# Splitting the kernel's tail between TensorE and VectorE, with a half-by-half final norm and store

A Trainium2 kernel in raw Bass, reviewed for correctness before it was run.

## The reference

~~~python
import jax, jax.numpy as jnp
from jax import lax
import numpy as np
D_MODEL = 1024
BATCH = 1
SEQ = 256
DEPTH = 2
N_A_LAYERS = DEPTH // 2
N_B_LAYERS = DEPTH - N_A_LAYERS
CONV_WIDTH = 3
SB_HEADS = 16
SB_HEAD_DIM = D_MODEL // SB_HEADS
Q_BLOCK = 128
PEER_HEADS = 8
PEER_N_KEYS = 128
PEER_N_EXPERTS = PEER_N_KEYS * PEER_N_KEYS
PEER_KEY_DIM = 128
PEER_QUERY_DIM = 2 * PEER_KEY_DIM
PEER_TOPK = 16
TOKEN_CHUNK = 128
RMS_EPS = 1e-6
kernel_name = "yoco_shortconv_stickbreaking_peer"
def rmsnorm(x, g):
    xf = x.astype(jnp.float32)
    y = xf * lax.rsqrt(jnp.mean(xf * xf, axis=-1, keepdims=True) + RMS_EPS)
    return (y * g.astype(jnp.float32)).astype(x.dtype)
def short_conv_mixer(xn, w_in, conv_k, w_out):
    L = xn.shape[1]
    b_gate, c_gate, h = jnp.split(xn @ w_in, 3, axis=-1)
    u = c_gate * h
    up = jnp.pad(u, ((0, 0), (CONV_WIDTH - 1, 0), (0, 0)))
    conv = up[:, 0:L] * conv_k[0]
    for i in range(1, CONV_WIDTH):
        conv = conv + up[:, i:i + L] * conv_k[i]
    return (b_gate * conv) @ w_out
def stick_breaking_attention(q, k, v):
    B, S, H, Dh = q.shape
    nb = S // Q_BLOCK
    scale = Dh ** -0.5
    q_blocks = q.reshape(B, nb, Q_BLOCK, H, Dh).transpose(1, 0, 3, 2, 4)
    k_pos = jnp.arange(S)
    def one_block(args):
        q_blk, blk = args
        z = jnp.einsum('bhqd,bhkd->bhqk', q_blk, k).astype(jnp.float32) * scale
        q_pos = blk * Q_BLOCK + jnp.arange(Q_BLOCK)
        causal = k_pos[None, :] < q_pos[:, None]
        log_not = jnp.where(causal, jax.nn.log_sigmoid(-z), 0.0)
        after = lax.cumsum(log_not, axis=3, reverse=True) - log_not
        w = jnp.where(causal, jnp.exp(jax.nn.log_sigmoid(z) + after), 0.0)
        return jnp.einsum('bhqk,bhkd->bhqd', w.astype(v.dtype), v)
    out = lax.map(one_block, (q_blocks, jnp.arange(nb)))
    return out.transpose(1, 0, 3, 2, 4).reshape(B, S, H * Dh)
def peer_ffn(xn, w_query, subkeys, u_tbl, v_tbl):
    B, S, D = xn.shape
    tok = xn.reshape(-1, TOKEN_CHUNK, D)
    def one_chunk(xc):
        C = xc.shape[0]
        q = (xc @ w_query).reshape(C, PEER_HEADS, 2, PEER_KEY_DIM)
        s = jnp.einsum('chpd,hpnd->chpn', q, subkeys).astype(jnp.float32)
        s1, i1 = lax.top_k(s[:, :, 0], PEER_TOPK)
        s2, i2 = lax.top_k(s[:, :, 1], PEER_TOPK)
        cand = (s1[..., :, None] + s2[..., None, :]).reshape(C, PEER_HEADS, PEER_TOPK * PEER_TOPK)
        top_s, top_c = lax.top_k(cand, PEER_TOPK)
        idx = (jnp.take_along_axis(i1, top_c // PEER_TOPK, axis=-1) * PEER_N_KEYS
               + jnp.take_along_axis(i2, top_c % PEER_TOPK, axis=-1))
        gate = jax.nn.softmax(top_s, axis=-1)
        act = jax.nn.gelu(jnp.einsum('chkd,cd->chk', u_tbl[idx], xc).astype(jnp.float32), approximate=False)
        coef = (gate * act).astype(xc.dtype)
        return jnp.einsum('chk,chkd->cd', coef, v_tbl[idx])
    return lax.map(one_chunk, tok).reshape(B, S, D)
def setup_inputs(seed: int = 0) -> dict:
    key = jax.random.key(seed)
    ks = jax.random.split(key, 16)
    D = D_MODEL
    f32 = jnp.float32
    nrm = lambda k, shape, s: jax.random.normal(k, shape, f32) * s
    return {
        "x": nrm(ks[0], (BATCH, SEQ, D), 1.0),
        "norm_mix": 1.0 + nrm(ks[1], (DEPTH, D), 0.02),
        "norm_ffn": 1.0 + nrm(ks[2], (DEPTH, D), 0.02),
        "conv_w_in": nrm(ks[3], (N_A_LAYERS, D, 3 * D), D ** -0.5),
        "conv_kernel": nrm(ks[4], (N_A_LAYERS, CONV_WIDTH, D), CONV_WIDTH ** -0.5),
        "conv_w_out": nrm(ks[5], (N_A_LAYERS, D, D), D ** -0.5),
        "norm_kv": 1.0 + nrm(ks[6], (D,), 0.02),
        "w_kv": nrm(ks[7], (D, 2 * SB_HEADS * SB_HEAD_DIM), D ** -0.5),
        "attn_w_q": nrm(ks[8], (N_B_LAYERS, D, SB_HEADS * SB_HEAD_DIM), D ** -0.5),
        "attn_w_o": nrm(ks[9], (N_B_LAYERS, SB_HEADS * SB_HEAD_DIM, D), D ** -0.5),
        "peer_w_query": nrm(ks[10], (DEPTH, D, PEER_HEADS * PEER_QUERY_DIM), D ** -0.5),
        "peer_subkeys": nrm(ks[11], (DEPTH, PEER_HEADS, 2, PEER_N_KEYS, PEER_KEY_DIM), PEER_KEY_DIM ** -0.5),
        "peer_u": nrm(ks[12], (DEPTH, PEER_N_EXPERTS, D), D ** -0.5),
        "peer_v": nrm(ks[13], (DEPTH, PEER_N_EXPERTS, D), PEER_HEADS ** -0.5),
        "norm_final": 1.0 + nrm(ks[14], (D,), 0.02),
    }
def reference(x, norm_mix, norm_ffn, conv_w_in, conv_kernel, conv_w_out, norm_kv, w_kv,
              attn_w_q, attn_w_o, peer_w_query, peer_subkeys, peer_u, peer_v, norm_final):
    B, S, D = x.shape
    h = x
    k_shared = None
    v_shared = None
    for layer in range(DEPTH):
        xn = rmsnorm(h, norm_mix[layer])
        if layer < N_A_LAYERS:
            h = h + short_conv_mixer(xn, conv_w_in[layer], conv_kernel[layer], conv_w_out[layer])
        else:
            j = layer - N_A_LAYERS
            q = (xn @ attn_w_q[j]).reshape(B, S, SB_HEADS, SB_HEAD_DIM)
            h = h + stick_breaking_attention(q, k_shared, v_shared) @ attn_w_o[j]
        h = h + peer_ffn(rmsnorm(h, norm_ffn[layer]), peer_w_query[layer], peer_subkeys[layer],
                         peer_u[layer], peer_v[layer])
        if layer == N_A_LAYERS - 1:
            k_flat, v_flat = jnp.split(rmsnorm(h, norm_kv) @ w_kv, 2, axis=-1)
            k_shared = k_flat.reshape(B, S, SB_HEADS, SB_HEAD_DIM).transpose(0, 2, 1, 3)
            v_shared = v_flat.reshape(B, S, SB_HEADS, SB_HEAD_DIM).transpose(0, 2, 1, 3)
    return rmsnorm(h, norm_final)
_drawn_inputs = setup_inputs
def setup_inputs(seed=0):
    import zlib
    import numpy as np
    out = dict(_drawn_inputs(seed))
    spreads = {}
    factors = {'norm_kv': 3.89, 'norm_final': 2.877}
    for name, (base, spread) in spreads.items():
        noise = np.random.default_rng([zlib.crc32(name.encode()), seed]).standard_normal(out[name].shape)
        drawn = base * np.exp(spread * noise) if base else spread * noise
        out[name] = __import__('jax').numpy.asarray(drawn.astype(out[name].dtype))
    for name, factor in factors.items():
        out[name] = (out[name] * factor).astype(out[name].dtype)
    return out
~~~

## The kernel before

This version passed the check below.

Parts that the change does not touch are left out, as marked.

~~~python
from contextlib import ExitStack
import concourse.bass as bass
from concourse import mybir
F32 = mybir.dt.float32
U32 = mybir.dt.uint32
ALU = mybir.AluOpType
ACT = mybir.ActivationFunctionType
AX_X = mybir.AxisListType.X
P = 128
EPS = 1e-6
FOUND = -3.0e38
MASKED = -1.0e4
COLS = 256
W_RING = 3
W_KEPT = 4
U_SLOTS = 8
V_SLOTS = 8
GROUP = 8
def trunk(nc, x, norm_mix, norm_ffn, conv_w_in, conv_kernel, conv_w_out, norm_kv, w_kv,
          attn_w_q, attn_w_o, peer_w_query, peer_subkeys, peer_u, peer_v, norm_final, out):
    _, T, D = x.shape
    LAYERS, HEADS, _, KEYS, KD = peer_subkeys.shape
    EXPERTS = peer_u.shape[1]
    TAPS = conv_kernel.shape[1]
    CH = T // P
    KT = D // P
    TOPK = 16
    DH = 64
    PAIRS = D // (2 * DH)
    NH = CH * HEADS
    STEPS = LAYERS * NH
    GROUPS = TOPK // GROUP
    assert (CH, KEYS, KD, COLS) == (2, P, P, 2 * P) and GROUPS == 2 and D == PAIRS * P and KT == PAIRS
    W_EARLY = (U_SLOTS + V_SLOTS) // 2
    assert U_SLOTS == GROUP and V_SLOTS == GROUP and TAPS == 3 and LAYERS == 2
    NB = D // COLS
    BY_DVE = GROUP // 2
    SLOTS = HEADS * GROUPS
    fills, FILL = [], {}
    turn = {"block": [0, 1], "side": [2, 3]}
    def fill(by, bank, *name):
        if bank in turn:
            turn[bank].reverse()
            bank = turn[bank][1]
        FILL[name] = len(fills)
        fills.append((by, bank))
    PARTS = ((2, "act"), (1, "dve"), (0, "dve"))
    LATER = [1, 2, 3, 0]
    def fills_of_conv(c, j, parts=PARTS):
        for part, by in parts:
            fill(by, "block", "conv", c, j, part)
    def fills_of_query(layer, c, hd):
        fill("act", "block", "query", layer, c, hd)
        fill("act", "side", "score", layer, c, hd)
    fill("act", "side", "vectors")
    for j in range(NB):
        if j < CH:
            for half in range(2):
                fill("dve", "side", "turn", "mix0", j, half)
        fills_of_conv(0, j)
    EARLY = LATER[0]
# ... lines 62 to 75 left out
    AT_ONCE = (0, 2)
    ASKED = {2: (0, 3), 4: (0, 4), 5: (1, 0), 6: (0, 5), 7: (1, 1), 8: (0, 6), 9: (1, 2), 10: (0, 7),
             11: (1, 3), 13: (1, 4), 15: (1, 5)}
    LAST_ASKED = [(1, 6), (1, 7)]
    QUERY_SLOT = {asked: i % 2 for i, asked in enumerate([(0, 0), (0, 1), AT_ONCE] + [ASKED[t] for t in sorted(ASKED)] + LAST_ASKED)}
# ... lines 81 to 114 left out
    PAIRS_OF_HEADS = HEADS // 2
# ... lines 116 to 224 left out
    KEPT = W_RING + W_EARLY
    EARLY_SLOTS = [1, 2, 18, 17, 0, 3, 16, 4, 5, 6, 7, 8, 9, 11, 12, 13, 14, 15, 0, 1, 2, 11, 12, 13, 14]
# ... lines 227 to 239 left out
    NORM_ORDER = [("mix0", 0), ("mix0", 1), ("ffn0", 0), ("ffn0", 1), ("kv", 0), ("ffn1", 0), ("kv", 1), ("ffn1", 1),
                  ("final", 0), ("final", 1)]
    with ExitStack() as ctx:
        def sb(name, shape, dt=F32):
            return ctx.enter_context(nc.sbuf_tensor(name, shape, dt))
        def sem(name):
            return ctx.enter_context(nc.semaphore(name))
# ... lines 247 to 322 left out
        sums = ctx.enter_context(nc.psum_tensor("sums", [P, 2, 512], F32))
        xn_near = ctx.enter_context(nc.psum_tensor("xn_near", [P, 2, 512], F32))
        banks = ctx.enter_context(nc.psum_tensor("banks", [P, 4, 512], F32))
# ... lines 326 to 369 left out
        def wait_input(eng, norm, c):
# ... lines 371 to 378 left out
            elif (norm, c) == ("final", 1):
                eng.wait_ge(stream_ready, 1)
            else:
                eng.wait_ge(chunk_added, CH * (norm == "final") + c + 1)
        def wide(at, n):
            return at.rearrange("p k n -> p (k n)").rearrange("p (k n) -> p k n", n=n)
        def wait_freed(eng, m):
            by, n = freed_by[m]
            eng.wait_ge(half_done if by == "half" else bank_done, n + 1)
        def normed_count(norm, c):
            return NORM_ORDER.index((norm, c)) + 1
        @block.sync
        def _(sp):
            sp.dma_start(h[:, 0, :], x[0, 0:P, :]).then_inc(x_loaded[0], 16)
            sp.dma_start(vec_rows[0:2 * KT, :], norm_mix.rearrange("l (k p) -> (l k) p", p=P)).then_inc(vec_loaded, 16)
            sp.dma_start(vec_rows[2 * KT:3 * KT, :], norm_kv.rearrange("(k p) -> k p", p=P)).then_inc(vec_loaded, 16)
            sp.dma_start(vec_rows[6 * KT:7 * KT, :], norm_ffn[1].rearrange("(k p) -> k p", p=P)).then_inc(vec_loaded, 16)
            sp.dma_start(vec_rows[7 * KT:8 * KT, :], norm_final.rearrange("(k p) -> k p", p=P)).then_inc(vec_loaded, 16)
            sp.dma_start(vec_rows[8 * KT:9 * KT, :], norm_ffn[0].rearrange("(k p) -> k p", p=P)).then_inc(vec_loaded, 16)
            sp.dma_start(vec_rows[3 * KT:6 * KT, :], conv_kernel[0].rearrange("t (k p) -> (t k) p", p=P)).then_inc(vec_loaded, 16)
            for m, (w, rows, col) in enumerate(blocks):
                if m == 2:
                    sp.dma_start(h[:, 1, :], x[0, P:T, :]).then_inc(x_loaded[1], 16)
                before, _ = before_in_slot(m)
                if before is not None:
                    wait_freed(sp, before)
                at = w_place[w_slot[m]]
                if col is None:
                    sp.dma_start(at.rearrange("p k n -> p (k n)").rearrange("p (k n) -> p k n", n=KD),
                                 w.rearrange("h s n d -> n (h s) d")).then_inc(w_landed[w_slot[m]], 16)
                else:
                    k, count = (0, KT) if rows == KT else rows
                    n = KT * COLS // count
                    sp.dma_start(wide(at, n),
                                 w.rearrange("(k p) n -> p k n", p=P)[:, k:k + count, col:col + n]).then_inc(w_landed[w_slot[m]], 16)
            for c in range(CH):
                sp.wait_ge(normed, normed_count("final", c))
                sp.dma_start(out[0, c * P:(c + 1) * P, :], xn[:, :]).then_inc(stored, 16)
            sp.wait_ge(stored, 16 * CH)
        @block.gpsimd
        def _(pool):
            nc.gpsimd.memset(ident[:], 0.0).then_inc(consts, 1)
            nc.gpsimd.memset(keep[:], 1.0).then_inc(consts, 1)
            nc.gpsimd.memset(hide[:], 0.0).then_inc(consts, 1)
            nc.gpsimd.memset(later[:], -1.0).then_inc(consts, 1)
            nc.gpsimd.memset(minus1[:], -1.0).then_inc(consts, 1)
            nc.gpsimd.iota(iota[:], pattern=[[1, TOPK]], base=0, channel_multiplier=0).then_inc(consts, 1)
            pool.wait_ge(consts, 6)
            nc.gpsimd.affine_select(out=ident[:], in_=ident[:], compare_op=ALU.not_equal, fill=1.0, base=0,
                                    pattern=[[-1, P]], channel_multiplier=1).then_inc(consts, 1)
            nc.gpsimd.affine_select(out=keep[:], in_=keep[:], compare_op=ALU.is_gt, fill=0.0, base=0,
                                    pattern=[[1, P]], channel_multiplier=-1).then_inc(consts, 1)
            nc.gpsimd.affine_select(out=hide[:], in_=hide[:], compare_op=ALU.is_gt, fill=MASKED, base=0,
                                    pattern=[[1, P]], channel_multiplier=-1).then_inc(consts, 1)
            nc.gpsimd.affine_select(out=later[:], in_=later[:], compare_op=ALU.is_ge, fill=0.0, base=0,
                                    pattern=[[-1, P]], channel_multiplier=1).then_inc(consts, 1)
            u_table = peer_u.rearrange("l e d -> (l e) d")
            v_table = peer_v.rearrange("l e d -> (l e) d")
            def early_weights_used(row):
                held = [m for m in range(len(blocks)) if w_slot[m] == W_RING + row // 2]
# ... lines 439 to 441 left out
            def gather_pair(i):
                for b in range(2):
# ... lines 444 to 446 left out
                    for g in range(GROUPS):
                        for j in range(GROUP):
                            if not (isinstance(n, int) and n == 0 and g == 0):
                                pool.wait_ge(dot_done, GROUP * (GROUPS * n + g - 1) + j + 1)
                                pool.sem_inc(slot_clear, 1)
                            elif j % 2 == 0:
# ... lines 453 to 457 left out
                        for j in range(GROUP):
# ... lines 459 to 462 left out
                            else:
                                pool.wait_ge(v_used, TOPK * n + k - V_SLOTS + 1)
                                pool.sem_inc(slot_clear, 1)
                            pool.indirect_dma_start(
                                v_row[j], None, v_table,
                                bass.IndirectOffsetOnAxis(ap=expert[b][:, k:k + 1], axis=0)).then_inc(v_landed[j], 16)
            gather_pair(0)
            with pool.Fori(1, STEPS // 2) as i:
                gather_pair(i)
        @block.tensor
        def _(pe):
# ... lines 474 to 486 left out
            def open_bank(*name):
                n = FILL[name]
                before = [f for f in range(n) if fills[f][1] == fills[n][1]]
                if before:
                    pe.wait_ge(bank_read[fills[before[-1]][0]], nth(before[-1]))
                return banks[:, fills[n][1], :]
            def weights_of(*name):
                m = BLOCK[name]
                pe.wait_ge(w_landed[w_slot[m]], 16 * (before_in_slot(m)[1] + 1))
                return w_place[w_slot[m]]
            def to_features(bank, w, xt, tokens):
# ... lines 498 to 528 left out
            def score_pair(c, m):
                wait_read(pe, "queries", c, m)
                bank = take("scoring", c, m)
                for r in range(4):
# ... lines 533 to 553 left out
            def transpose_norm(norm, c):
                pe.wait_ge(normed, normed_count(norm, c))
                for half in range(2):
                    bank = take("turn", norm, c, half)
# ... lines 558 to 562 left out
                to_features(take("query", layer, c, hd), weights_of("query", layer, hd), xT[:, :, c * P:(c + 1) * P], P)
            def score(layer, c, hd):
                wait_read(pe, "query", layer, c, hd)
                bank = take("score", layer, c, hd)
                for p in range(2):
                    last = nc.tensor.matmul(bank[:, p * P:(p + 1) * P], queryT[:, query_slot(layer, c, hd), p, :],
                                            subT[:, 2 * hd + p, :], start=True, stop=True)
                last.then_inc(bank_done, 1)
            def combine(n, b, g, end=TOPK):
                first = isinstance(n, int) and n % HEADS == 0
                if g == 0 and first and n:
                    pe.wait_ge(chunk_added, n // HEADS)
                for k in range(g * GROUP, min(end, (g + 1) * GROUP)):
                    pe.wait_ge(diag_ready, TOPK * n + k + 1)
                    pe.wait_ge(v_landed[k % V_SLOTS], 16 * (GROUPS * n + g + 1))
                    for half in range(2):
                        last = nc.tensor.matmul(sums[:, half, :], diag[:, k % GROUP, :],
                                                v_row[k % V_SLOTS][:, half * 512:(half + 1) * 512],
                                                start=(first and k == 0), stop=(k == end - 1),
                                                skip_group_check=True)
                    last.then_inc(v_used, 1)
            def combine_pair(i):
                for b in range(2):
                    for g in range(GROUPS):
                        combine(2 * i + b, b, g)
            def transpose_subkeys(layer, quarters=range(2 * HEADS // 4)):
                raw = weights_of("subkeys", layer).rearrange("p k n -> p (k n)")
                for n in quarters:
                    bank = take("subkeys", layer, n)
                    for q in range(4):
                        r = 4 * n + q
                        last = nc.tensor.transpose(bank[:, q * P:(q + 1) * P], raw[:, r * KD:(r + 1) * KD], ident[:])
                    last.then_inc(bank_done, 1)
            def spread_half(bank, norm, half):
                for q in range(4):
                    r = norm * KT + 4 * half + q
                    last = nc.tensor.matmul(bank[:, q * P:(q + 1) * P], ident[0:9 * KT, r:r + 1].to_broadcast([9 * KT, P]),
                                            vec_rows[:, :], start=True, stop=True)
                return last
            def spread_gain(c):
                for half in range(2):
                    spread_half(take("gain", c, half), 6 + c, half).then_inc(bank_done, 1)
            def logits(c, j):
                for e in range(2):
# ... lines 607 to 615 left out
            def exponents(c, j):
                pe.wait_ge(soft_ready, NB * c + j + 1)
                for e in range(2):
                    bank, s = bank_of("z", c, j, e), notlog[:, e, :]
# ... lines 620 to 627 left out
            def heads_out(c, j):
                pe.wait_ge(weight_ready, NB * c + j + 1)
                bank = take("heads", c, j)
                for e in range(2):
# ... lines 632 to 640 left out
            def mixer_slot(c, t):
# ... lines 642 to 649 left out
                if t == 1:
                    wait_read(pe, "turn", "kv", c, 1)
                    if c == 0:
                        for asked in LAST_ASKED:
# ... lines 654 to 658 left out
                if t == 2:
                    wait_read(pe, "qry", c, 0)
                    logits(c, 0)
                    first_half(half_to_tokens, kvT, "values", c, 0)
# ... lines 663 to 669 left out
                if t == 4:
                    second_half(half_to_features, kvT, "keys", c)
                    heads_out(c, 0)
                    wait_read(pe, "qry", c, 1)
                    logits(c, 1)
                if t == 5:
                    first_half(half_to_features, mixT, "qrys", c)
                    second_half(half_to_features, mixT, "qrys", c)
                if t == 6:
                    first_half(half_to_tokens, kvT, "values", c, 1)
                    heads_out(c, 1)
                    wait_read(pe, "qrys", c)
                    logits(c, 2)
                if t == 7:
                    second_half(half_to_tokens, kvT, "values", c, 1)
                if t == 8:
                    if c == 0:
                        transpose_subkeys(1, [0])
                    else:
                        query_pair(0, 3)
                    wait_read(pe, "values", c, 1)
                    heads_out(c, 2)
                    logits(c, 3)
# ... lines 693 to 697 left out
                if t == 10:
                    if c == 0:
                        transpose_subkeys(1, [3])
                    heads_out(c, 3)
                    wait_read(pe, "heads", c, 2)
                    out_block(c, 0)
                    out_block(c, 1)
                if t == 11:
                    wait_read(pe, "heads", c, 3)
                    out_block(c, 2)
                    out_block(c, 3)
                    if c == 0:
                        spread_gain(c)
                if t == 12:
                    transpose_norm("ffn1", c)
                    wait_read(pe, "turn", "ffn1", c, 1)
                    query_pair(c, 0)
                if t == 13:
# ... lines 716 to 720 left out
                if t == 15:
                    score_pair(c, 1)
            pe.wait_ge(consts, 10)
            pe.wait_ge(vec_loaded, 16 * 6)
            bank = take("vectors")
            nc.tensor.transpose(bank[:, 0:48], vec_rows[0:48, :], ident[0:48, 0:48]).then_inc(bank_done, 1)
            for half in range(2):
                spread_half(xn_near[:, half, :], 8, half).then_inc(gain_spread, 1)
# ... lines 729 to 731 left out
            for j in range(NB):
                if j < CH:
                    transpose_norm("mix0", j)
                if j == 0:
                    wait_read(pe, "turn", "mix0", 0, 1)
                conv_group(0, j)
            wait_read(pe, "conv", 0, NB - 1, 0)
            for half in range(2):
                out_half(0, half)
            conv_group(1, LATER[0], PARTS[:1])
            transpose_subkeys(0)
            transpose_norm("ffn0", 0)
            wait_read(pe, "turn", "ffn0", 0, 1)
            query(0, 0, 0)
            score(0, 0, 0)
# ... lines 747 to 751 left out
            for t in range(SLOTS):
# ... lines 753 to 755 left out
                if t == 5:
                    wait_read(pe, "turn", "ffn0", 1, 1)
                if t in ASKED:
                    query(0, *ASKED[t])
# ... lines 760 to 763 left out
                if t in (1, 2):
                    wait_read(pe, "conv", 1, LATER[-1], 0)
                    out_half(1, t - 1)
                if t == 1:
# ... lines 768 to 770 left out
                        spread_half(take("gain0", half), 8, half).then_inc(bank_done, 1)
                if t == 4:
                    transpose_norm("ffn0", 1)
            for c in range(CH):
                for t in range(SLOTS):
                    n = HEADS * (1 + c) + t // GROUPS
                    combine(n, n % 2, t % GROUPS)
                    mixer_slot(c, t)
            first = (STEPS - HEADS) // 2
            combine(2 * first, 0, 0)
            query_pair(1, 2)
            combine(2 * first, 0, 1)
            score_pair(1, 2)
            query_pair(1, 3)
            combine(2 * first + 1, 1, 0)
            score_pair(1, 3)
            combine(2 * first + 1, 1, 1)
            with pe.Fori(first + 1, STEPS // 2 - 1) as i:
                combine_pair(i)
            for g in range(GROUPS):
                combine(STEPS - 2, 0, g)
            for g in range(GROUPS):
                combine(STEPS - 1, 1, g, TOPK - BY_DVE)
            assert taken[0] == len(fills) and halved[0] == len(halves)
        @block.scalar
        def _(act):
            steps = [0]
            def own(ins):
                ins.then_inc(act_step, 1)
                steps[0] += 1
                act.wait_ge(act_step, steps[0])
            read_last = [-1]
            def read(name, dst, view=lambda bank: bank, scale=1.0):
                n = FILL[name]
                assert fills[n][0] == "act" and n > read_last[0], name
                read_last[0] = n
                act.wait_ge(bank_done, n + 1)
                nc.scalar.activation(dst, view(banks[:, fills[n][1], :]), ACT.Copy, scale=scale).then_inc(bank_read["act"], 1)
            def by_tokens(bank):
                return bank.rearrange("p (k t) -> p k t", t=P)
            def norm_sums(norm, c):
                wait_input(act, norm, c)
                nc.scalar.activation(normed_at(norm, c), h[:, c, :], ACT.Square, accum_out=stat[:, 0, c:c + 1]).then_inc(squares, 1)
                act.wait_ge(means, normed_count(norm, c))
                own(nc.scalar.activation(stat[:, 2, c:c + 1], stat[:, 1, c:c + 1], ACT.Ln))
                nc.scalar.activation(stat[:, 3, c:c + 1], stat[:, 2, c:c + 1], ACT.Exp, scale=-0.5).then_inc(estimates, 1)
            def turned_subkeys(layer, quarters=range(2 * HEADS // 4)):
                for j in quarters:
                    read(("subkeys", layer, j), subT[:, 4 * j:4 * j + 4, :], by_tokens)
            def turned_norm(norm, c, dst):
                for half in range(2):
                    read(("turn", norm, c, half), dst[:, 4 * half:4 * half + 4, :], by_tokens)
            last_in_slot = [None, None]
            def queries(layer, c, hd):
                slot = query_slot(layer, c, hd)
                if last_in_slot[slot]:
                    wait_filled(act, *last_in_slot[slot])
                last_in_slot[slot] = ("score", layer, c, hd)
                read(("query", layer, c, hd), queryT[:, slot, :, :],
                     lambda bank: bank[:, 0:2 * P].rearrange("p (s t) -> p s t", s=2))
            def scored(layer, c, hd):
                read(("score", layer, c, hd), scores[:, c * HEADS + hd, :], lambda bank: bank[:, 0:2 * KEYS])
            def gates(n, b):
                act.wait_ge(top_ready, n + 1)
                nc.scalar.activation(gate[b][:], top[b][:], ACT.Exp, bias=negmax[:, b:b + 1],
                                     accum_out=gate_sum[:, b:b + 1]).then_inc(gate_done, 1)
            def weigh(n, b, g, part=None):
                js = range(GROUP) if part is None else range(part * GROUP // 2, (part + 1) * GROUP // 2)
                ks = slice(g * GROUP + js.start, g * GROUP + js.stop)
                act.wait_ge(dot_done, TOPK * n + ks.stop)
                nc.scalar.activation(gelu[b][:, ks], dots[b][:, ks], ACT.Gelu).then_inc(gelu_done, 1)
                if part == 1:
                    return
                act.wait_ge(coef_ready, GROUPS * n + g + 1 + (part or 0))
                for j in js:
                    k = g * GROUP + j
                    if not (isinstance(n, int) and n == 0 and g == 0):
                        act.wait_ge(v_used, TOPK * n + k - GROUP + 1)
                    nc.scalar.activation(diag[:, j, :], ident[:], ACT.Copy, scale=coef[b][:, k:k + 1]).then_inc(diag_ready, 1)
            def weigh_pair(i, last=False):
                for b in range(2):
                    n = 2 * i + b
                    weigh(n, b, 0)
                    if not (last and b == 1):
                        gates(n + 1, 1 - b)
                    if last and b == 1:
                        for part in range(2):
                            weigh(n, b, 1, part)
                    else:
                        weigh(n, b, 1)
            def z_banks(c, j):
                return banks[:, 2:4, (1 - c) * T:]
            def logs(c, j):
                wait_filled(act, "z", c, j, 1)
                s = soft[:, :, (1 - c) * T:]
                nc.scalar.preload_act_table_set("natural_log_exp_and_others")
                own(nc.scalar.activation(s, z_banks(c, j), ACT.Abs))
                own(nc.scalar.activation(s, s, ACT.Exp, scale=-1.0))
                nc.scalar.activation(s, s, ACT.Ln, bias=1.0).then_inc(log_done, 1)
            def weights(c, j):
                wait_read(act, "z", c, j, 1)
                s = soft[:, :, (1 - c) * T:]
                nc.scalar.activation(s, s, ACT.Exp).then_inc(weight_ready, 1)
            def pair_scored(c, m):
                read(("scoring", c, m), pair_at(c, m))
# ... lines 876 to 880 left out
            def gain_made(c):
                act.wait_ge(normed, normed_count(*(("ffn0", 1), ("ffn1", 1))[c]))
                for half in range(2):
                    read(("gain", c, half), gain[:, half * 512:(half + 1) * 512])
# ... lines 885 to 1015 left out
                    if t % GROUPS == 0:
                        gates(n + 1, 1 - n % 2)
                    mixer_slot(c, t)
            first = (STEPS - HEADS) // 2
            pair_scored(1, 1)
            weigh(2 * first, 0, 0)
            gates(2 * first + 1, 1)
            nc.scalar.preload_act_table_set("natural_log_exp_and_others")
            norm_sums("final", 0)
            weigh(2 * first, 0, 1)
            pair_queried(1, 2)
            pair_scored(1, 2)
            weigh(2 * first + 1, 1, 0)
            gates(2 * first + 2, 0)
            pair_queried(1, 3)
            weigh(2 * first + 1, 1, 1)
            pair_scored(1, 3)
            with act.Fori(first + 1, STEPS // 2 - 1) as i:
                weigh_pair(i)
            weigh_pair(STEPS // 2 - 1, last=True)
            nc.scalar.preload_act_table_set("natural_log_exp_and_others")
            act.wait_ge(stored, 16)
            norm_sums("final", 1)
        @block.vector
        def _(dve):
            done = [0]
            NEAR = [("ffn0", 0), ("ffn0", 1), ("ffn1", 0), ("ffn1", 1)]
            done_near = [0]
            def mark(ins):
                ins.then_inc(dve_step, 1)
                done[0] = done[0] + 1
                return done[0]
            def need(value):
                dve.wait_ge(dve_step, value)
            def need_apart(value):
                need(value)
                if not isinstance(value, int):
                    dve.sem_inc(search_clear, 1)
            def norm_stream(norm, c):
                mean, y, r, t = (stat[:, q, c:c + 1] for q in (1, 3, 4, 5))
                dve.wait_ge(squares, normed_count(norm, c))
                nc.vector.tensor_scalar(mean, stat[:, 0, c:c + 1], 1.0 / D, EPS, ALU.mult, ALU.add).then_inc(means, 1)
                dve.wait_ge(estimates, normed_count(norm, c))
                need(mark(nc.vector.tensor_tensor(t, y, y, ALU.mult)))
                need(mark(nc.vector.tensor_tensor(t, t, mean, ALU.mult)))
                need(mark(nc.vector.tensor_scalar(t, t, -0.5, 1.5, ALU.mult, ALU.add)))
                need(mark(nc.vector.tensor_tensor(r, y, t, ALU.mult)))
                if norm in ("mix0", "kv"):
                    nc.vector.tensor_scalar(normed_at(norm, c), h[:, c, :], r, None, ALU.mult).then_inc(normed, 1)
                else:
                    by = gain
# ... lines 1067 to 1071 left out
                    else:
                        wait_read(dve, "gain", norm == "final", 1)
                    nc.vector.scalar_tensor_tensor(out=xn[:, :], in0=h[:, c, :], scalar=r, in1=by,
                                                   op0=ALU.mult, op1=ALU.mult).then_inc(normed, 1)
            def turned_norm(norm, c, outs):
                for half in range(2):
# ... lines 1078 to 1083 left out
            def add_mixer(c):
                for half in range(2):
                    at = h[:, c, half * 512:(half + 1) * 512]
                    if c == 0:
                        dve.wait_ge(out_done, half + 1)
                        nc.vector.tensor_tensor(at, sums[:, half, :], at, ALU.add).then_inc(out_added, 1)
                    else:
                        wait_filled(dve, "out0", half)
                        nc.vector.tensor_tensor(at, bank_of("out0", half), at, ALU.add).then_inc(bank_read["dve"], 1)
            def top16(values, indices, src, scratch, start):
                need_apart(start)
# ... lines 1095 to 1102 left out
            def find_experts(n, at, b, layer):
# ... lines 1104 to 1112 left out
                need(e)
                nc.vector.tensor_scalar(negmax[:, b:b + 1], top[b][:, 0:1], -1.0, None, ALU.mult).then_inc(top_ready, 1)
                mark(nc.vector.tensor_scalar(digit[:, 0, :], cand_i[:], 4, None, ALU.logical_shift_right))
                d = mark(nc.vector.tensor_scalar(digit[:, 1, :], cand_i[:], TOPK - 1, None, ALU.bitwise_and))
# ... lines 1117 to 1129 left out
                need(d)
                nc.vector.tensor_scalar(expert[b][:], expert_f[:], float(layer * EXPERTS), None, ALU.add).then_inc(expert_ready, 1)
            def near(c):
                dve.wait_ge(normed, normed_count(*NEAR[done_near[0]]))
                assert NEAR[done_near[0]][1] == c
                done_near[0] += 1
                need(mark(nc.vector.tensor_copy(xn_near[:, :, :].rearrange("p a d -> p (a d)"), xn[:, :])))
            def dot_group(n, b, g, js=range(GROUP)):
                for j in js:
                    k = g * GROUP + j
                    dve.wait_ge(u_landed[j], 16 * (GROUPS * n + g + 1))
                    nc.vector.scalar_tensor_tensor(out=u_row[j], in0=u_row[j], scalar=1.0,
                                                   in1=xn_near[:, :, :].rearrange("p a d -> p (a d)"),
                                                   op0=ALU.mult, op1=ALU.mult,
                                                   accum_out=dots[b][:, k:k + 1]).then_inc(dot_done, 1)
            def add_chunk(n, chunk, rows=TOPK):
                dve.wait_ge(v_used, TOPK * n + rows)
                nc.vector.tensor_tensor(h[:, chunk, :], sums[:, :, :].rearrange("p a d -> p (a d)"), h[:, chunk, :],
                                        ALU.add).then_inc(chunk_added, 1)
            def coefficients(n, b, g, part=None):
                dve.wait_ge(gelu_done, GROUPS * n + g + 1 + (part or 0))
                if g == 0:
# ... lines 1152 to 1191 left out
            def softplus(c, j):
# ... lines 1193 to 1197 left out
                nc.vector.tensor_tensor(d, d, keep[:].unsqueeze(1).unsqueeze(1).to_broadcast([P, 2, 2, P]),
                                        ALU.mult).then_inc(soft_ready, 1)
            def exponent(c, j):
                dve.wait_ge(expo_ready, NB * c + j + 1)
                if c:
                    nc.vector.tensor_scalar(soft[:, :, 0:T], banks[:, 2:4, 0:T], 0.0, None, ALU.min)
                for e in range(2):
                    nc.vector.scalar_tensor_tensor(out=soft[:, e, T:].rearrange("p (q t) -> p q t", t=P),
                                                   in0=bank_of("z", c, j, e)[:, T:].rearrange("p (q t) -> p q t", t=P),
                                                   scalar=0.0, in1=hide[:].unsqueeze(1).to_broadcast([P, 2, P]),
                                                   op0=ALU.min, op1=ALU.add).then_inc(bank_read["dve"], 1)
            def mixer_slot(c, t):
                if t == 0:
# ... lines 1211 to 1219 left out
                if t == 12:
                    for half in range(2):
                        wait_filled(dve, "out", c, half)
                        at = h[:, c, half * 512:(half + 1) * 512]
                        nc.vector.tensor_tensor(at, bank_of("out", c, half), at, ALU.add).then_inc(bank_read["dve"], 1)
                    norm_stream("ffn1", c)
            for b in range(2):
# ... lines 1227 to 1231 left out
            def conv_group(c, j):
# ... lines 1233 to 1237 left out
                nc.vector.tensor_tensor(u[:, :, TAPS - 1 + at.start:TAPS - 1 + at.stop], c_bank, conv_h[:, j % 2, :, at],
                                        ALU.mult).then_inc(bank_read["dve"], 1)
                wait_read(dve, "conv", c, j, 1)
                if c == 0:
# ... lines 1242 to 1256 left out
                wait_filled(dve, "conv", c, j, 0)
                nc.vector.tensor_tensor(gatedT[:, 2 * j:2 * j + 2, at], b_bank, y, ALU.mult).then_inc(bank_read["dve"], 1)
            for j in range(NB):
                conv_group(0, j)
# ... lines 1261 to 1288 left out
                for t in range(SLOTS):
                    hd = t // GROUPS
                    n = HEADS * (1 + c) + hd
                    b = n % 2
                    if t % GROUPS == 0:
                        if hd + 1 < HEADS:
                            step(n, b, chunk, n + 1 - NH * c, c,
                                 scored=("scoring", 0, (hd + 1) // 2) if c else ("score", 0, 1, hd + 1))
                        else:
                            step(n, b, chunk, n + 1 - NH, 1, scored=("scoring", c, 0))
                    else:
                        second_group(n, b)
                    mixer_slot(c, t)
            first = (STEPS - HEADS) // 2
            step(2 * first, 0, 1, HEADS + 1, 1, scored=("scoring", 1, 0))
            norm_stream("final", 0)
            second_group(2 * first, 0)
            step(2 * first + 1, 1, 1, HEADS + 2, 1, scored=("scoring", 1, 1))
            second_group(2 * first + 1, 1)
            looped_pairs(first + 1, STEPS // 2 - 1, per, 1, 1)
            expert_pair(STEPS // 2 - 1, 1, 1, last=True)
            for k in range(TOPK - BY_DVE, TOPK):
                if k == TOPK - 2:
                    add_chunk(STEPS - 1, 1, TOPK - BY_DVE)
                    dve.wait_ge(chunk_added, CH * LAYERS)
                j = k % V_SLOTS
                dve.wait_ge(v_landed[j], 16 * (GROUPS * (STEPS - 1) + 2))
                if k == TOPK - BY_DVE:
                    dve.wait_ge(coef_ready, GROUPS * STEPS + 1)
                need(mark(nc.vector.scalar_tensor_tensor(out=h[:, 1, :], in0=v_row[j], scalar=coef[1][:, k:k + 1],
                                                         in1=h[:, 1, :], op0=ALU.mult, op1=ALU.add)))
            dve.sem_inc(stream_ready, 1)
            norm_stream("final", 1)
_INS = ["x", "norm_mix", "norm_ffn", "conv_w_in", "conv_kernel", "conv_w_out", "norm_kv", "w_kv", "attn_w_q",
        "attn_w_o", "peer_w_query", "peer_subkeys", "peer_u", "peer_v", "norm_final"]
def kernel(**inputs):
    import numpy as _np
    import concourse.bacc as _bacc
    from concourse import mybir as _mybir
    from concourse.bass_utils import run_bass_kernel_spmd as _run
    nc = _bacc.Bacc("TRN2", target_bir_lowering=False, num_devices=1)
    arrays, args = {}, []
    for name in _INS:
        a = _np.ascontiguousarray(inputs[name])
        arrays[f"in_{name}"] = a
        args.append(nc.dram_tensor(f"in_{name}", a.shape, _mybir.dt.from_np(a.dtype), kind="ExternalInput").ap())
    shape = inputs["x"].shape
    args.append(nc.dram_tensor("out_stream", shape, _mybir.dt.float32, kind="ExternalOutput").ap())
    trunk(nc, *args)
    r = _run(nc, [arrays], core_ids=[0])
    return r.results[0]["out_stream"]
~~~

## The change

The last eight expert rows of the last step are redistributed: TensorE accumulates rows 8, 9, 10 and 12 and the second half of row 15, while VectorE adds rows 11, 13 and 14 and the first half of row 15 straight into the stream. The final norm of the second chunk then works by column halves. Each half's sum of squares starts as soon as that half is complete, the gain multiply of the first half overlaps the statistics, and each half is stored when it is ready. This should shorten the serial tail at the end of the kernel.

~~~diff
--- before.py
+++ after.py
@@ -33,9 +33,10 @@
     assert (CH, KEYS, KD, COLS) == (2, P, P, 2 * P) and GROUPS == 2 and D == PAIRS * P and KT == PAIRS
     W_EARLY = (U_SLOTS + V_SLOTS) // 2
     assert U_SLOTS == GROUP and V_SLOTS == GROUP and TAPS == 3 and LAYERS == 2
     NB = D // COLS
-    BY_DVE = GROUP // 2
+    TAIL_PE = (8, 9, 10, 12)
+    TAIL_DVE = (11, 13, 14)
     SLOTS = HEADS * GROUPS
     fills, FILL = [], {}
     turn = {"block": [0, 1], "side": [2, 3]}
     def fill(by, bank, *name):
@@ -410,12 +411,15 @@
                     k, count = (0, KT) if rows == KT else rows
                     n = KT * COLS // count
                     sp.dma_start(wide(at, n),
                                  w.rearrange("(k p) n -> p k n", p=P)[:, k:k + count, col:col + n]).then_inc(w_landed[w_slot[m]], 16)
-            for c in range(CH):
-                sp.wait_ge(normed, normed_count("final", c))
-                sp.dma_start(out[0, c * P:(c + 1) * P, :], xn[:, :]).then_inc(stored, 16)
-            sp.wait_ge(stored, 16 * CH)
+            sp.wait_ge(normed, normed_count("final", 0))
+            sp.dma_start(out[0, 0:P, :], xn[:, :]).then_inc(stored, 16)
+            for half in range(2):
+                cols = slice(half * D // 2, (half + 1) * D // 2)
+                sp.wait_ge(normed, normed_count("final", 1) + half)
+                sp.dma_start(out[0, P:T, cols], xn[:, cols]).then_inc(stored, 16)
+            sp.wait_ge(stored, 16 * 3)
         @block.gpsimd
         def _(pool):
             nc.gpsimd.memset(ident[:], 0.0).then_inc(consts, 1)
             nc.gpsimd.memset(keep[:], 1.0).then_inc(consts, 1)
@@ -580,8 +584,22 @@
                                                 v_row[k % V_SLOTS][:, half * 512:(half + 1) * 512],
                                                 start=(first and k == 0), stop=(k == end - 1),
                                                 skip_group_check=True)
                     last.then_inc(v_used, 1)
+            def combine_tail(n):
+                for i, k in enumerate(TAIL_PE):
+                    pe.wait_ge(diag_ready, TOPK * n + GROUP + i + 1)
+                    pe.wait_ge(v_landed[k % V_SLOTS], 16 * (GROUPS * n + 2))
+                    for half in range(2):
+                        last = nc.tensor.matmul(sums[:, half, :], diag[:, k % GROUP, :],
+                                                v_row[k % V_SLOTS][:, half * 512:(half + 1) * 512],
+                                                start=False, stop=(half == 0 and k == TAIL_PE[-1]), skip_group_check=True)
+                    last.then_inc(v_used, 1)
+                k = TOPK - 1
+                pe.wait_ge(diag_ready, TOPK * n + GROUP + len(TAIL_PE) + 1)
+                pe.wait_ge(v_landed[k % V_SLOTS], 16 * (GROUPS * n + 2))
+                nc.tensor.matmul(sums[:, 1, :], diag[:, k % GROUP, :], v_row[k % V_SLOTS][:, 512:D],
+                                 start=False, stop=True, skip_group_check=True).then_inc(v_used, 1)
             def combine_pair(i):
                 for b in range(2):
                     for g in range(GROUPS):
                         combine(2 * i + b, b, g)
@@ -788,10 +806,10 @@
             with pe.Fori(first + 1, STEPS // 2 - 1) as i:
                 combine_pair(i)
             for g in range(GROUPS):
                 combine(STEPS - 2, 0, g)
-            for g in range(GROUPS):
-                combine(STEPS - 1, 1, g, TOPK - BY_DVE)
+            combine(STEPS - 1, 1, 0)
+            combine_tail(STEPS - 1)
             assert taken[0] == len(fills) and halved[0] == len(halves)
         @block.scalar
         def _(act):
             steps = [0]
@@ -838,13 +856,13 @@
                 js = range(GROUP) if part is None else range(part * GROUP // 2, (part + 1) * GROUP // 2)
                 ks = slice(g * GROUP + js.start, g * GROUP + js.stop)
                 act.wait_ge(dot_done, TOPK * n + ks.stop)
                 nc.scalar.activation(gelu[b][:, ks], dots[b][:, ks], ACT.Gelu).then_inc(gelu_done, 1)
-                if part == 1:
-                    return
                 act.wait_ge(coef_ready, GROUPS * n + g + 1 + (part or 0))
                 for j in js:
                     k = g * GROUP + j
+                    if part is not None and k not in TAIL_PE + (TOPK - 1,):
+                        continue
                     if not (isinstance(n, int) and n == 0 and g == 0):
                         act.wait_ge(v_used, TOPK * n + k - GROUP + 1)
                     nc.scalar.activation(diag[:, j, :], ident[:], ACT.Copy, scale=coef[b][:, k:k + 1]).then_inc(diag_ready, 1)
             def weigh_pair(i, last=False):
@@ -1033,10 +1051,15 @@
             with act.Fori(first + 1, STEPS // 2 - 1) as i:
                 weigh_pair(i)
             weigh_pair(STEPS // 2 - 1, last=True)
             nc.scalar.preload_act_table_set("natural_log_exp_and_others")
-            act.wait_ge(stored, 16)
-            norm_sums("final", 1)
+            for half in range(2):
+                cols = slice(half * D // 2, (half + 1) * D // 2)
+                act.wait_ge(stream_ready, half + 1)
+                nc.scalar.activation(u_row[0][:, cols], h[:, 1, cols], ACT.Square, accum_out=stat[:, 0, half:half + 1]).then_inc(squares, 1)
+            act.wait_ge(means, normed_count("final", 1))
+            own(nc.scalar.activation(stat[:, 2, 1:2], stat[:, 1, 1:2], ACT.Ln))
+            nc.scalar.activation(stat[:, 3, 1:2], stat[:, 2, 1:2], ACT.Exp, scale=-0.5).then_inc(estimates, 1)
         @block.vector
         def _(dve):
             done = [0]
             NEAR = [("ffn0", 0), ("ffn0", 1), ("ffn1", 0), ("ffn1", 1)]
@@ -1306,20 +1329,39 @@
             step(2 * first + 1, 1, 1, HEADS + 2, 1, scored=("scoring", 1, 1))
             second_group(2 * first + 1, 1)
             looped_pairs(first + 1, STEPS // 2 - 1, per, 1, 1)
             expert_pair(STEPS // 2 - 1, 1, 1, last=True)
-            for k in range(TOPK - BY_DVE, TOPK):
-                if k == TOPK - 2:
-                    add_chunk(STEPS - 1, 1, TOPK - BY_DVE)
-                    dve.wait_ge(chunk_added, CH * LAYERS)
+            last = STEPS - 1
+            dve.wait_ge(coef_ready, GROUPS * STEPS + 1)
+            halves_of_d = [slice(half * D // 2, (half + 1) * D // 2) for half in range(2)]
+            for k, cols in [(k, slice(0, D)) for k in TAIL_DVE] + [(TOPK - 1, halves_of_d[0])]:
                 j = k % V_SLOTS
-                dve.wait_ge(v_landed[j], 16 * (GROUPS * (STEPS - 1) + 2))
-                if k == TOPK - BY_DVE:
-                    dve.wait_ge(coef_ready, GROUPS * STEPS + 1)
-                need(mark(nc.vector.scalar_tensor_tensor(out=h[:, 1, :], in0=v_row[j], scalar=coef[1][:, k:k + 1],
-                                                         in1=h[:, 1, :], op0=ALU.mult, op1=ALU.add)))
-            dve.sem_inc(stream_ready, 1)
-            norm_stream("final", 1)
+                dve.wait_ge(v_landed[j], 16 * (GROUPS * last + 2))
+                need(mark(nc.vector.scalar_tensor_tensor(out=h[:, 1, cols], in0=v_row[j][:, cols], scalar=coef[1][:, k:k + 1],
+                                                         in1=h[:, 1, cols], op0=ALU.mult, op1=ALU.add)))
+            for half, cols in enumerate(halves_of_d):
+                dve.wait_ge(v_used, TOPK * last + GROUP + len(TAIL_PE) + half)
+                nc.vector.tensor_tensor(h[:, 1, cols], sums[:, half, :], h[:, 1, cols], ALU.add).then_inc(stream_ready, 1)
+            mean, y, r, t = (stat[:, q, 1:2] for q in (1, 3, 4, 5))
+            dve.wait_ge(stored, 16)
+            dve.wait_ge(stream_ready, 1)
+            by_gain = mark(nc.vector.tensor_tensor(xn[:, halves_of_d[0]], h[:, 1, halves_of_d[0]], gain[:, halves_of_d[0]], ALU.mult))
+            count = normed_count("final", 1)
+            dve.wait_ge(squares, count)
+            need(mark(nc.vector.tensor_scalar(mean, stat[:, 0, 0:1], 1.0 / D, EPS, ALU.mult, ALU.add)))
+            dve.wait_ge(squares, count + 1)
+            nc.vector.scalar_tensor_tensor(out=mean, in0=stat[:, 0, 1:2], scalar=1.0 / D, in1=mean,
+                                           op0=ALU.mult, op1=ALU.add).then_inc(means, 1)
+            dve.wait_ge(estimates, count)
+            need(mark(nc.vector.tensor_tensor(t, y, y, ALU.mult)))
+            need(mark(nc.vector.tensor_tensor(t, t, mean, ALU.mult)))
+            need(mark(nc.vector.tensor_scalar(t, t, -0.5, 1.5, ALU.mult, ALU.add)))
+            need(mark(nc.vector.tensor_tensor(r, y, t, ALU.mult)))
+            need(by_gain)
+            nc.vector.tensor_scalar(xn[:, halves_of_d[0]], xn[:, halves_of_d[0]], r, None, ALU.mult).then_inc(normed, 1)
+            dve.wait_ge(stream_ready, 2)
+            nc.vector.scalar_tensor_tensor(out=xn[:, halves_of_d[1]], in0=h[:, 1, halves_of_d[1]], scalar=r,
+                                           in1=gain[:, halves_of_d[1]], op0=ALU.mult, op1=ALU.mult).then_inc(normed, 1)
 _INS = ["x", "norm_mix", "norm_ffn", "conv_w_in", "conv_kernel", "conv_w_out", "norm_kv", "w_kv", "attn_w_q",
         "attn_w_o", "peer_w_query", "peer_subkeys", "peer_u", "peer_v", "norm_final"]
 def kernel(**inputs):
     import numpy as _np
~~~

## The check

The check is the build for the chip, then a run in the instruction-level simulator with its race detector on. The run must end, and the outputs must be finite and agree with the reference within bounds. The ways it can end:

A. it passes
B. a data race: two accesses to the same memory (SBUF, PSUM or DRAM) that nothing orders, a PSUM bank conflict among them
C. a semaphore race: a wait that different increments can meet, or an increment or clear that is not ordered with a wait and can change what the wait sees
D. deadlock or hang: instructions wait on each other for ever, whether the build finds the cycle, the simulator stops, or the run times out
E. NaN or inf turns up in an output or on the way
F. wrong values: finite, but they differ from the reference by more than the check allows
G. a read of memory that was never written or still holds another tile's data, or an access out of bounds
H. the build refuses the kernel: no space, an operand or instruction that the hardware rules do not allow, or a check of the builder such as low-precision accumulation
I. the chip stops the program with an error

## The review, before the run

Numbers used: STEPS = 32, so the last step is n = 31, `TOPK * n` = 496 and `GROUPS * n` = 62.

**Coverage of rows 8–15.** TensorE takes 8, 9, 10, 12 and columns 512: of 15. VectorE takes 11, 13, 14 and columns :512 of 15. Every row and half appears once.

**diag_ready.** It stands at 504 after group 0. Part 0 of `weigh` builds k = 8, 9, 10 and skips 11. Part 1 builds 12 and 15. The count runs 505 to 509. `combine_tail` waits for 505..508 in the order of `TAIL_PE`, then 509 for k = 15. Both sides use slot k − 8.

**diag reuse.** The largest wait is `v_used` ≥ 504 for k = 15, which `combine(STEPS - 1, 1, 0)` supplies.

**coef_ready.** ScalarE waits for 64, then 65. VectorE already waited for 65 before the change, so part 1 does increment it. The wait for 65 also covers `coef[1][:, 11]`, written by part 0.

**Cycle check.** Coefficients of part 1 need gelu 65. That needs ScalarE past `v_used` 499, which depends only on group 0. No cycle.

**sums (PSUM).** `v_used` is 508 after row 12 and 509 after the half row. VectorE reads half 0 at 508 and half 1 at 509. While it reads half 0, TensorE can only be writing `sums[:, 1, :]`. Each half is 512 fp32, one 2 KiB bank. The Trainium skill's "PSUM — Partial Sum Buffer" makes different banks safe for concurrent engines. Stop flags fall on each half's last matmul, and no `start` clears the running sum.

**h[:, 1, :].** Each tail product is followed by `need(mark(...))`. The two adds increment `stream_ready` to 1 and 2. ScalarE waits `half + 1`, and VectorE waits 1 and then 2 before reading its own results. Reads of half 0 overlap only the write of half 1. `chunk_added` no longer reaches 4, but the only visible wait for 4 was removed; TensorE and the final norm of chunk 0 need at most 3.

**u_row[0] as scratch.** Its last writer is the dot of k = 8. ScalarE has waited for `dot_done` 512 in part 1, and that dot itself followed `u_landed`. No gather remains.

**stat.** `stat[:, 0, 0:1]` is reused for the first half. VectorE's last read of it preceded `means` = 9, which ScalarE awaited. `squares` goes 9 → 10 → 11, matching waits for `count` and `count + 1`. The first mean includes EPS and is followed by `need`. The second adds the other half and increments `means` to 10, so EPS is counted once. VectorE's later read of `mean` follows `estimates` ≥ 10.

**xn.** The first store still reads it, and `dve.wait_ge(stored, 16)` precedes the first overwrite. No other store can have been issued, because the next one needs `normed` 10, which VectorE gives later. `normed` 10 and 11 release the column halves. The DMA of half 0 overlaps only the write of half 1. The final wait for 48 is the full count of three DMAs, consistent with the Trainium skill's "DMA: Bandwidth & Descriptors".

**gain.** There is no new wait, but `norm_stream("final", 0)` on the same engine already waited for the final gain, and nothing rewrites it afterwards.

**Same-engine dependencies.** `by_gain`, `r`, `t` and `mean` all have a completed wait before use. The Trainium skill's "VectorE: DVE Perf Modes" says that the DRAIN does not make a same-engine read-after-write safe.

**Numerics.** Only the summation order and the place of the gain multiply change.

**Least trusted.** The scratch writes into `u_row[0]`, whose declaration and aliases are not shown, and the two unordered stores whose rows interleave in `out`. Their columns are disjoint. A leftover use of `BY_DVE` in unseen lines is the only other build risk.

Chances: A 88%, B 4%, C 2%, D 2%, E 0.5%, F 1.5%, G 0.5%, H 1.5%, I 0%.

Forecast: A

## The result

The version passed the check. It also gave the right result on a Trainium2 chip.

## Which parts matter

Each of these was run through the same check:

- the change without its part at lines 414 to 417 (from `for c in range(CH):`) of the kernel before: failed with a data race ("RaceCondition: Single-core race (core 0) / READ(xn) without proper synchronization with prior op WRITE(xn) which is DVE instruction #1615, but this READ is only synchronized with DVE instructions through #1614. The current op is SDMA packets on HWDGE queue of SP (qSPDynamicHW) engines 0,1,2,3,4,5,6,7,8,9,10,11,12,13,14,15 (#77 on engine 0). / Prior Instruction I-9664 : DVE TensorScalarPtr wait:S[stream_ready]>=2 out=[dt.float32@xn_set+512:[[1024, 128], [1, 512]]] in=[dt.float32@h_set+1536:[[2048, 128], [1, 512]], dt.float32@stat_set+9:[[12, 128], [1, 1]]")

## Why

The full change passed the check and gave the right result on the chip. The only left-out run restores the old store loop, and it decides one place: the pairing of the stores with the new count of `normed`.

**Output stores against `xn`.** `normed` stands at 9 before the last norm. VectorE now raises it twice, to 10 after `xn[:, halves_of_d[0]]` and to 11 after `xn[:, halves_of_d[1]]`. The new stores wait `normed_count("final", 1) + half`, which is 10 and 11, and each reads only `xn[:, cols]`.

With the old loop, the store of chunk 1 waits for 10 but reads all of `xn`. The tool reports that read against a write at `xn_set+512`, which is the second half, issued with `S[stream_ready]>=2`. The read is ordered "only ... through #1614", while the write is #1615. Splitting the producer changed what 10 means, so the consumer's wait, or the range it reads, had to change with it.

**Reuse of `xn` after the first store.** Before, ScalarE's `act.wait_ge(stored, 16)` held back the statistics, and so VectorE's write, until chunk 0 had been stored. That line is gone. VectorE now waits itself with `dve.wait_ge(stored, 16)` before `by_gain`, its first new write of `xn`. Only one store can be in flight there, because the next needs `normed` 10. Dropping the wait without this replacement would leave the first store's read unordered with that write (not run).

**`sums`.** `v_used` reaches 508 after row 12 and 509 after the half of row 15. VectorE waits `TOPK * last + GROUP + len(TAIL_PE) + half`, which is 508 and 509. During the read of half 0, TensorE can only write `sums[:, 1, :]`, and each half is one 2 KiB bank. Waiting for 508 on both halves would let the add of half 1 meet the matmul of row 15 (not run).

**`diag` and `diag_ready`.** ScalarE skips rows outside `TAIL_PE + (TOPK - 1,)`, so it adds five increments, 505 to 509, in the order 8, 9, 10, 12, 15. `combine_tail` waits for the same five values in the same order. The old formula `TOPK * n + k + 1` would have asked for 512 at row 15, a count never reached (not run).

**Sums of squares.** ScalarE waits for `stream_ready` 1 and 2 and writes two columns of `stat`. VectorE waits for `squares` 10 and 11. It puts `EPS` into the first mean only, adds the second half, then raises `means` to 10 once. An `EPS` in both would double it; a `means` increment after the first half would let ScalarE take `Ln` too early (neither run).

**`u_row[0]` as scratch.** Its last visible use is the dot of row 8, which completes before ScalarE's wait for `dot_done` 512 in part 1.

**Stream half 0.** The row products each end in `need(mark(...))`, and VectorE waits for `stream_ready` 1 before reading its own add.

**Not settled.** Only the store part was left out, so the reasons for the other places rest on counting. No run shows how large the rounding change is or whether the tail became faster.

## On a chip

The version also gave the right result on a Trainium2 chip, so no question about the output is left open for that run. VectorE's read of `sums[:, 0, :]` may overlap TensorE's write of `sums[:, 1, :]`; these are different banks, and the check, which also looks for PSUM bank conflicts, reported none. No timing is shown.

## The review in hindsight

The forecast was right. The step that matters most is "`normed` 10 and 11 release the column halves": the left-out run shows that the whole-width store at 10 races with the write of the second half. The same paragraph closed the other side of `xn`, by finding that `dve.wait_ge(stored, 16)` precedes the first overwrite and that no other store could then be in flight.

The review also worked out 505 to 509 for `diag_ready` and 508 and 509 for `v_used`, where an unchanged formula would have gone wrong. It put the two stores among its least trusted places, for their interleaved rows in `out`. Their disjoint columns held up in the simulator. No real flaw is visible.

## What to carry to other kernels

When one producing compute instruction is split in two on the same engine and each part increments the same semaphore, every consumer must be counted again: the old count now promises only the first part. Here a store left at the old count, reading the whole buffer, was reported as a race with the second part's write. Check the wait and the range of the read together.
